# Start-up reworked (first modulation matmuls, RMS sums, first hidden tile, issue-order gates), and the early weight splits for the MLP up-projection widened

A Trainium2 kernel in Tile, reviewed for correctness before it was run.

## The reference

~~~python
import math
import jax, jax.numpy as jnp
from jax import lax
import numpy as np
D_MODEL = 2048
BATCH = 1
SEQ = 256
DEPTH = 1
A_HEADS = 8
A_EXPAND = 128
A_HEAD_V = 128
A_WIDTH = A_HEADS * A_EXPAND
A_CHUNK = 16
B_GROUPS = ((128, 1), (512, 4), (2048, 16))
B_HEADS_PER_GROUP = 4
B_HEADS = B_HEADS_PER_GROUP * len(B_GROUPS)
B_HEAD_DIM = 64
B_WIDTH = B_HEADS * B_HEAD_DIM
B_OUT = B_HEADS_PER_GROUP * B_HEAD_DIM
C_WIDTH = 768
C_KERNEL = 31
REL_BUCKETS = 32
REL_MAX_DIST = 2048
D_FF = 4 * D_MODEL
N_BRANCH = 3
IN_SPLITS = (A_WIDTH, A_WIDTH, A_HEADS * A_HEAD_V, A_HEADS * A_HEAD_V,
             B_WIDTH, B_WIDTH, B_WIDTH, C_WIDTH, C_WIDTH)
IN_WIDTH = sum(IN_SPLITS)
EPS = 1e-6
MASK_VALUE = -1e30
TINY = 1e-30
kernel_name = "hybrid_hgrn2_dilated_conformer_block"
def rms_norm(x, w):
    xf = x.astype(jnp.float32)
    y = xf * lax.rsqrt(jnp.mean(xf * xf, axis=-1, keepdims=True) + EPS)
    return (y * w).astype(x.dtype)
def layer_norm(x, g, b):
    xf = x.astype(jnp.float32)
    mu = jnp.mean(xf, axis=-1, keepdims=True)
    var = jnp.mean(jnp.square(xf - mu), axis=-1, keepdims=True)
    return ((xf - mu) * lax.rsqrt(var + EPS) * g + b).astype(x.dtype)
def split_cols(a, sizes):
    idx = [int(v) for v in np.cumsum(sizes)[:-1]]
    return jnp.split(a, idx, axis=-1)
def hgrn2_mixer(q_pre, f_pre, inp, og, lb, norm_w):
    f32 = jnp.float32
    Bsz, S, _ = q_pre.shape
    H, K, V, C = A_HEADS, A_EXPAND, A_HEAD_V, A_CHUNK
    N = S // C
    def chunks(a, d):
        return a.astype(f32).reshape(Bsz, N, C, H, d).transpose(0, 3, 1, 2, 4)
    lb = jnp.maximum(lb.astype(f32), 0.0).reshape(H, K)[None, :, None, None, :]
    z = chunks(f_pre, K)
    log_f = jnp.logaddexp(jnp.log(lb + TINY), jnp.log1p(-lb) + jax.nn.log_sigmoid(z))
    k = (1.0 - lb) * jax.nn.sigmoid(-z)
    q = jax.nn.silu(chunks(q_pre, K))
    v = chunks(inp, V)
    b = jnp.cumsum(log_f, axis=3)
    causal = jnp.tril(jnp.ones((C, C), bool))
    decay = jnp.exp(jnp.where(causal[:, :, None],
                              b[..., :, None, :] - b[..., None, :, :], MASK_VALUE))
    attn = jnp.einsum('bhntk,bhntsk,bhnsk->bhnts', q, decay, k)
    o = jnp.einsum('bhnts,bhnsv->bhntv', attn, v)
    b_last = b[..., -1, :]
    delta = jnp.einsum('bhnck,bhncv->bhnkv', k * jnp.exp(b_last[..., None, :] - b), v)
    def step(state, xs):
        dec, dlt = xs
        return dec[..., None] * state + dlt, state
    _, s_prev = lax.scan(step, jnp.zeros((Bsz, H, K, V), f32),
                         (jnp.moveaxis(jnp.exp(b_last), 2, 0), jnp.moveaxis(delta, 2, 0)))
    s_prev = jnp.moveaxis(s_prev, 0, 2)
    o = o + jnp.einsum('bhnck,bhnkv->bhncv', q * jnp.exp(b), s_prev)
    o = o.transpose(0, 2, 3, 1, 4).reshape(Bsz, S, H, V)
    o = rms_norm(o, norm_w) * jax.nn.silu(og.astype(f32).reshape(Bsz, S, H, V))
    return o.reshape(Bsz, S, H * V).astype(q_pre.dtype)
def t5_bucket(dist):
    exact = REL_BUCKETS // 2
    d = jnp.maximum(dist, 1).astype(jnp.float32)
    large = exact + (jnp.log(d / exact) / math.log(REL_MAX_DIST / exact)
                     * (REL_BUCKETS - exact)).astype(jnp.int32)
    return jnp.where(dist < exact, dist, jnp.clip(large, exact, REL_BUCKETS - 1))
def dilated_window_group(q, k, v, bias_tab, window, dil):
    f32 = jnp.float32
    Bsz, S, H, Dh = q.shape
    J = window // dil
    Q = J
    L = S // dil
    nb = -(-L // Q)
    Lp = nb * Q
    def strided(a):
        a = a.reshape(Bsz, L, dil, H, Dh).transpose(0, 2, 1, 3, 4)
        return jnp.pad(a, ((0, 0), (0, 0), (0, Lp - L), (0, 0), (0, 0)))
    def band(a):
        a = jnp.pad(a, ((0, 0), (0, 0), (Q, 0), (0, 0), (0, 0))).reshape(Bsz, dil, nb + 1, Q, H, Dh)
        return jnp.concatenate([a[:, :, :-1], a[:, :, 1:]], axis=3)
    qb = strided(q).reshape(Bsz, dil, nb, Q, H, Dh)
    kb, vb = band(strided(k)), band(strided(v))
    steps = jnp.arange(Q)[:, None] + Q - jnp.arange(2 * Q)[None, :]
    key_pos = jnp.arange(nb)[:, None] * Q + jnp.arange(2 * Q)[None, :] - Q
    valid = ((steps >= 0) & (steps <= J))[None] & (key_pos >= 0)[:, None, :]
    bias = bias_tab[t5_bucket(jnp.clip(steps, 0, J) * dil)].transpose(2, 0, 1)
    logits = (jnp.einsum('brnqhd,brnkhd->brnhqk', qb, kb).astype(f32) * (Dh ** -0.5)
              + bias.astype(f32))
    logits = jnp.where(valid[None, None, :, None], logits, MASK_VALUE)
    m = jnp.max(logits, axis=-1, keepdims=True)
    p = jnp.exp(logits - m)
    z = jnp.sum(p, axis=-1, keepdims=True)
    o = jnp.einsum('brnhqk,brnkhd->brnqhd', p / z, vb.astype(f32))
    lse = (m + jnp.log(z))[..., 0]
    o = o.reshape(Bsz, dil, Lp, H, Dh)[:, :, :L].transpose(0, 2, 1, 3, 4).reshape(Bsz, S, H, Dh)
    lse = (lse.transpose(0, 1, 2, 4, 3).reshape(Bsz, dil, Lp, H)[:, :, :L]
           .transpose(0, 2, 1, 3).reshape(Bsz, S, H))
    return o, lse
def dilated_attention_mixer(q, k, v, rel_bias):
    Bsz, S, _ = q.shape
    shp = (Bsz, S, B_HEADS, B_HEAD_DIM)
    q, k, v = q.reshape(shp), k.reshape(shp), v.reshape(shp)
    outs, lses = [], []
    for g, (window, dil) in enumerate(B_GROUPS):
        hs = slice(g * B_HEADS_PER_GROUP, (g + 1) * B_HEADS_PER_GROUP)
        o, lse = dilated_window_group(q[:, :, hs], k[:, :, hs], v[:, :, hs],
                                      rel_bias[:, hs], window, dil)
        outs.append(o)
        lses.append(lse)
    alpha = jax.nn.softmax(jnp.stack(lses, axis=0), axis=0)
    out = jnp.sum(alpha[..., None] * jnp.stack(outs, axis=0), axis=0)
    return out.reshape(Bsz, S, B_OUT).astype(q.dtype)
def conv_module(a, gate, conv_w, conv_b, ln_g, ln_b):
    u = a * jax.nn.sigmoid(gate)
    y = lax.conv_general_dilated(u, conv_w[:, None, :], window_strides=(1,),
                                 padding=((C_KERNEL - 1, 0),),
                                 dimension_numbers=('NWC', 'WIO', 'NWC'),
                                 feature_group_count=C_WIDTH) + conv_b
    return jax.nn.silu(layer_norm(y, ln_g, ln_b))
def setup_inputs(seed: int = 0) -> dict:
    key = jax.random.key(seed)
    ks = jax.random.split(key, 26)
    f32 = jnp.float32
    def nrm(k, shape, scale):
        return jax.random.normal(k, shape, f32) * scale
    D = D_MODEL
    return {
        "x": nrm(ks[0], (BATCH, SEQ, D), 1.0),
        "c": nrm(ks[1], (BATCH, D), 1.0),
        "rel_bias": nrm(ks[2], (REL_BUCKETS, B_HEADS), 0.5),
        "hgrn_lb_logits": nrm(ks[3], (DEPTH, A_WIDTH), 1.0),
        "w_ada": nrm(ks[4], (DEPTH, D, 6 * D), 0.3 * D ** -0.5),
        "b_ada": nrm(ks[5], (DEPTH, 6 * D), 0.02),
        "mix_norm_pre": 1.0 + nrm(ks[6], (DEPTH, D), 0.05),
        "mix_norm_post": 1.0 + nrm(ks[7], (DEPTH, D), 0.05),
        "w_in": nrm(ks[8], (DEPTH, D, IN_WIDTH), D ** -0.5),
        "w_gate": nrm(ks[9], (DEPTH, D, N_BRANCH * D), D ** -0.5),
        "b_gate": nrm(ks[10], (DEPTH, N_BRANCH * D), 0.02),
        "hgrn_norm_w": 1.0 + nrm(ks[11], (DEPTH, A_HEAD_V), 0.05),
        "conv_w": nrm(ks[12], (DEPTH, C_KERNEL, C_WIDTH), C_KERNEL ** -0.5),
        "conv_b": nrm(ks[13], (DEPTH, C_WIDTH), 0.02),
        "conv_ln_g": 1.0 + nrm(ks[14], (DEPTH, C_WIDTH), 0.05),
        "conv_ln_b": nrm(ks[15], (DEPTH, C_WIDTH), 0.02),
        "w_a_out": nrm(ks[16], (DEPTH, A_HEADS * A_HEAD_V, D), (A_HEADS * A_HEAD_V) ** -0.5),
        "w_b_out": nrm(ks[17], (DEPTH, B_OUT, D), B_OUT ** -0.5),
        "w_c_out": nrm(ks[18], (DEPTH, C_WIDTH, D), C_WIDTH ** -0.5),
        "w_o": nrm(ks[19], (DEPTH, D, D), D ** -0.5),
        "mlp_norm_pre": 1.0 + nrm(ks[20], (DEPTH, D), 0.05),
        "mlp_norm_post": 1.0 + nrm(ks[21], (DEPTH, D), 0.05),
        "w_up": nrm(ks[22], (DEPTH, D, D_FF), D ** -0.5),
        "w_down": nrm(ks[23], (DEPTH, D_FF, D), D_FF ** -0.5),
    }
def reference(x, c, rel_bias, hgrn_lb_logits, w_ada, b_ada, mix_norm_pre, mix_norm_post,
              w_in, w_gate, b_gate, hgrn_norm_w, conv_w, conv_b, conv_ln_g, conv_ln_b,
              w_a_out, w_b_out, w_c_out, w_o, mlp_norm_pre, mlp_norm_post, w_up, w_down):
    Bsz, S, D = x.shape
    sm = jax.nn.softmax(hgrn_lb_logits.astype(jnp.float32), axis=0)
    lower_bounds = jnp.cumsum(sm, axis=0) - sm[0]
    c_act = jax.nn.silu(c)
    for l in range(DEPTH):
        mod = c_act @ w_ada[l] + b_ada[l]
        sh1, sc1, g1, sh2, sc2, g2 = jnp.split(mod[:, None, :], 6, axis=-1)
        h = rms_norm(x, mix_norm_pre[l]) * (1.0 + sc1) + sh1
        a_q, a_f, a_i, a_g, b_q, b_k, b_v, c_a, c_g = split_cols(h @ w_in[l], IN_SPLITS)
        ya = hgrn2_mixer(a_q, a_f, a_i, a_g, lower_bounds[l], hgrn_norm_w[l])
        yb = dilated_attention_mixer(b_q, b_k, b_v, rel_bias)
        yc = conv_module(c_a, c_g, conv_w[l], conv_b[l], conv_ln_g[l], conv_ln_b[l])
        gates = jax.nn.sigmoid(h @ w_gate[l] + b_gate[l]).reshape(Bsz, S, N_BRANCH, D)
        merged = (gates[:, :, 0] * (ya @ w_a_out[l])
                  + gates[:, :, 1] * (yb @ w_b_out[l])
                  + gates[:, :, 2] * (yc @ w_c_out[l]))
        x = x + g1 * rms_norm(merged @ w_o[l], mix_norm_post[l])
        h = rms_norm(x, mlp_norm_pre[l]) * (1.0 + sc2) + sh2
        y = jnp.square(jax.nn.relu(h @ w_up[l])) @ w_down[l]
        x = x + g2 * rms_norm(y, mlp_norm_post[l])
    return x
_drawn_inputs = setup_inputs
def setup_inputs(seed=0):
    import zlib
    import numpy as np
    out = dict(_drawn_inputs(seed))
    spreads = {}
    factors = {'rel_bias': 8.653,
     'mix_norm_pre': 4.502,
     'mix_norm_post': 5.817,
     'b_gate': 8.0,
     'hgrn_norm_w': 8.0,
     'conv_b': 43.276,
     'conv_ln_g': 53.994,
     'conv_ln_b': 200.0,
     'mlp_norm_pre': 5.399,
     'mlp_norm_post': 5.914}
    for name, (base, spread) in spreads.items():
        noise = np.random.default_rng([zlib.crc32(name.encode()), seed]).standard_normal(out[name].shape)
        drawn = base * np.exp(spread * noise) if base else spread * noise
        out[name] = __import__('jax').numpy.asarray(drawn.astype(out[name].dtype))
    for name, factor in factors.items():
        out[name] = (out[name] * factor).astype(out[name].dtype)
    return out
~~~

## The kernel before

This version passed the check below.

Parts that the change does not touch are left out, as marked.

~~~python
from contextlib import ExitStack
import numpy as np
import concourse.bass as bass
import concourse.tile as tile
from concourse import mybir
from concourse._compat import with_exitstack
F32 = mybir.dt.float32
F32R = mybir.dt.float32r
I32 = mybir.dt.int32
U8 = mybir.dt.uint8
AF = mybir.ActivationFunctionType
ALU = mybir.AluOpType
AX = mybir.AxisListType
PSUM = bass.MemoryType.PSUM
DRAM = bass.MemoryType.DRAM
P = 128
D = 2048
S = 256
KT = D // P
EPS = 1e-6
TINY = 1e-30
NEG = -1e30
U0 = 13
CH_STEPS = 2
CH_COST = 0.5
STRIPS = [[0], [1, 2], [3, 4], [5, 6, 7]]
BLS = 0.4
GRP = 4
LEAD = 0
B_V = 1.4
B_G = 1.2
B_P = 1.0
LA = 5
SA = 4
W0 = 32
WG = 1.25
WG2 = 1.25
WP = 0.6
WO = 1.2
VEC = {}
_o = 0
for _n, _w in (("c", 16), ("lb", 8), ("b1", 32), ("b2", 32), ("bg1", 16), ("bg2", 16),
               ("n1", 16), ("n2", 16), ("np1", 16), ("np2", 16), ("bg", 48), ("cw", 186), ("cb", 6), ("lng", 6), ("lnb", 6),
               ("hw", 1)):
    VEC[_n] = (_o, _o + _w)
    _o += _w
NVEC = _o
@with_exitstack
def hybrid_block(ctx: ExitStack, tc: tile.TileContext, a, out, dbg=None):
    nc = tc.nc
    dbg = dbg or {}
    cst = ctx.enter_context(tc.tile_pool(name="cst", bufs=1))
    s4p = ctx.enter_context(tc.tile_pool(name="s4p", bufs=1))
    wp = ctx.enter_context(tc.tile_pool(name="wp", bufs=1))
    sm = ctx.enter_context(tc.tile_pool(name="sm", bufs=1))
    dram = ctx.enter_context(tc.tile_pool(name="dram", bufs=1, space=DRAM))
    psg = ctx.enter_context(tc.tile_pool(name="psg", bufs=3, space=PSUM))
    psm = ctx.enter_context(tc.tile_pool(name="psm", bufs=2, space=PSUM))
# ... lines 59 to 63 left out
    def s4(shape, dt=F32):
        return s4p.tile(shape, dt, tag="s4", name=nm("s4"), bufs=NS4)
    NS2 = 9
    def s2(shape, dt=F32):
        return sm.tile(shape, dt, tag="s2", name=nm("s2"), bufs=NS2)
    def small(shape, tag, bufs=2, dt=F32):
        return sm.tile(shape, dt, tag=tag, name=nm(tag), bufs=bufs)
    def bank():
        return psm.tile([P, 512], F32, tag="m", name=nm("m"))
    def dump(name, ap):
        if name in dbg:
            nc.sync.dma_start(dbg[name], ap)
    vec = cst.tile([P, NVEC], F32, name="vec")
    nc.sync.dma_start(vec, a["vec"])
    def V(n):
        lo, hi = VEC[n]
        return vec[:, lo:hi]
    ident = cst.tile([P, P], F32, name="ident")
    ones = cst.tile([P, P], F32, name="ones")
    masks = cst.tile([P, 7, 64], U8, name="masks")
    raw_n, hi_n, lo_n = 6, 6, 6
    def load(src, shape):
        t = wp.tile(shape, F32, tag="raw", name=nm("raw"), bufs=raw_n)
        nc.sync.dma_start(t, src.rearrange("p (a b) -> p a b", a=shape[1]))
        return t
    gate = []
    def split(raw, shape, eng=None, extra=False):
        if extra:
            h, l = s4(shape, F32R), s4(shape, F32R)
        else:
            h = wp.tile(shape, F32R, tag="hi", name=nm("hi"), bufs=hi_n)
            l = wp.tile(shape, F32R, tag="lo", name=nm("lo"), bufs=lo_n)
        with ExitStack() as st:
            for g in gate:
                st.enter_context(tc.issue_after(g))
            nc.scalar.copy(h, raw)
            (eng or nc.vector).tensor_sub(l, raw, h.bitcast(F32))
        return h, l
    chain = []
    filler = []
    def add_side(prio, gen, fill=False):
        q = filler if fill else chain
        q.append((prio, len(q), gen))
        q.sort(key=lambda e: e[:2])
    def step(q):
        while q:
            try:
                return next(q[0][2])
            except StopIteration:
                q.pop(0)
        return None
    def work(budget):
        if budget <= 0:
            return
        for _ in range(CH_STEPS):
            c = step(chain)
            if c is None:
                break
            budget -= c * CH_COST
        while budget > 0:
            c = step(filler)
            if c is None:
                break
            budget -= c
        while budget > 0 and not filler:
            c = step(chain)
            if c is None:
                break
            budget -= c
    class Job:
        def __init__(self, src, shape, fn, ada=False, budget=1.3, keep=0, wait=False, lo_eng=None, extra=False):
            self.src, self.shape, self.fn, self.ada, self.budget = src, shape, fn, ada, budget
            self.keep = keep
            self.wait = wait
            self.lo_eng = lo_eng
            self.extra = extra
            self.raw = self.hl = None
    ahead = []
    def run(jobs, la=5, sa=3):
        n = len(jobs)
        nl = ns = 0
        for i, j in enumerate(jobs):
            while nl < n and nl <= i + la and sum(jobs[k].hl is None for k in range(max(i, 0), nl)) < raw_n:
                jobs[nl].raw = load(jobs[nl].src, jobs[nl].shape)
                nl += 1
            def one_ahead():
                nonlocal ns, nl
                while jobs[ns].ada:
                    ns += 1
                while nl <= ns:
                    jobs[nl].raw = load(jobs[nl].src, jobs[nl].shape)
                    nl += 1
                jobs[ns].hl = split(jobs[ns].raw, jobs[ns].shape, jobs[ns].lo_eng, jobs[ns].extra)
                ns += 1
            ahead[:] = [one_ahead]
            while ns < nl and ns <= i + sa:
                if not jobs[ns].ada:
                    live = sum(jobs[k].hl is not None and not jobs[k].extra and (k >= i or k + jobs[k].keep >= i) for k in range(max(0, i - 12), ns))
                    if live >= hi_n and not jobs[ns].extra or jobs[ns].wait and ns > i:
                        break
                    one_ahead()
                else:
                    ns += 1
            if j.ada:
                j.fn(j.raw)
                j.hl = ()
            else:
                j.fn(*j.hl)
            work(j.budget)
    def rsqrt(dst, src, scale, shape):
        if shape[1] > 8:
            v, y, t = s2(shape), s2(shape, I32), s2(shape)
        else:
            v, y, t = small(shape, "rv", bufs=1), small(shape, "ry", bufs=1, dt=I32), small(shape, "rt", bufs=1)
        nc.vector.tensor_scalar(v, src, scale, EPS, op0=ALU.mult, op1=ALU.add)
        nc.vector.tensor_scalar(y, v.bitcast(I32), 1, None, op0=ALU.logical_shift_right)
        nc.vector.tensor_scalar(y, y, -1.0, float(0x5F3759DF), op0=ALU.mult, op1=ALU.add)
        yf = y.bitcast(F32)
        for it in range(3):
            nc.vector.scalar_tensor_tensor(t, yf, -0.5, yf, op0=ALU.mult, op1=ALU.mult)
            nc.vector.tensor_mul(t, t, v)
            nc.vector.scalar_tensor_tensor(dst if it == 2 else yf, t, 1.5, yf, op0=ALU.add, op1=ALU.mult)
    epst = cst.tile([P, 1], F32, name="epst")
    nc.gpsimd.memset(epst, EPS)
    def rsqrt_col(dst, parts, scale):
        sc, v, t = small([P, 1], "rc", bufs=4), small([P, 1], "rc", bufs=4), small([P, 1], "rc", bufs=4)
        nc.vector.tensor_reduce(sc, parts, axis=AX.X, op=ALU.add)
        with tc.issue_after(st_ln[0].ins):
            nc.scalar.activation(t, sc, AF.Ln, scale=scale, bias=epst)
        nc.vector.tensor_scalar(v, sc, scale, EPS, op0=ALU.mult, op1=ALU.add)
        e = nc.scalar.activation(sc, t, AF.Exp, scale=-0.5)
        nc.vector.scalar_tensor_tensor(t, sc, -0.5, sc, op0=ALU.mult, op1=ALU.mult)
        nc.vector.tensor_mul(t, t, v)
        nc.vector.scalar_tensor_tensor(dst, t, 1.5, sc, op0=ALU.add, op1=ALU.mult)
        return e.ins
    def mm_a(ps, h, l, na, ah, al, first, last, tk=None):
        t0, t1 = (0, S) if tk is None else (tk * P, (tk + 1) * P)
        bk = ps if isinstance(ps, list) else [ps[:, 0, :], ps[:, 1, :]]
        head = first and tk != 1
        for i in range(na):
            f, e = head and i == 0, last and i == na - 1
            x, y = ah[i][:, t0:t1], al[i][:, t0:t1]
            for j in range(h.shape[2] // P):
                o = bk[j // 2][:, (j % 2) * S + t0:(j % 2) * S + t1]
                w = slice(j * P, (j + 1) * P)
                b0, b1 = j % 2 == 0, j % 2 == 1
                nc.tensor.matmul(o, h[:, i, w], x, start=f and b0, stop=False, skip_group_check=True)
                nc.tensor.matmul(o, h[:, i, w], y, start=False, stop=False, skip_group_check=True)
                nc.tensor.matmul(o, l[:, i, w], x, start=False, stop=e and b1, skip_group_check=True)
    def mm_b(ps, h, l, na, ah, al, first, last, tts=(0, 1)):
        n = h.shape[2]
        for i in range(na):
            f, e = first and i == 0, last and i == na - 1
            for t in tts:
                o = ps[t][:, :n] if isinstance(ps, list) else ps[:, t, :n]
                tk = slice(t * P, (t + 1) * P)
                nc.tensor.matmul(o, ah[i][:, tk], h[:, i, :], start=f, stop=False)
                nc.tensor.matmul(o, ah[i][:, tk], l[:, i, :], start=False, stop=False)
                nc.tensor.matmul(o, al[i][:, tk], h[:, i, :], start=False, stop=e)
    def ps_unit():
        return psg.tile([P, 2, 512], F32, tag="g", name=nm("g"))
    cact = cst.tile([P, 16], F32, name="cact")
    nc.scalar.activation(cact, V("c"), AF.Sigmoid)
    nc.vector.tensor_mul(cact, cact, V("c"))
    cbc = []
    def bcast_cols(ps, cols, n):
        for j in range(n):
            nc.tensor.matmul(ps[:, j * P:(j + 1) * P], cols[:, j:j + 1].to_broadcast([P, P]), ident, start=True, stop=True)
    def make_cbc():
        for q in range(2):
            cbc.append(s4([P, 1024]))
            ps = ps_unit().rearrange("p a b -> p (a b)")
            bcast_cols(ps, cact[:, 8 * q:8 * q + 8], 8)
            nc.scalar.copy(cbc[q], ps)
    def ada_jobs(ct0, n, finish, budget=0.0):
        st = {}
        def fn(raw, q):
            if q == 0:
                st["p"] = small([P, 2 * n], "adap", bufs=3)
            raw = raw[:, 0, :]
            nc.vector.scalar_tensor_tensor(raw, raw, 1.0, cbc[q % 2], op0=ALU.mult, op1=ALU.mult,
                                           accum_out=st["p"][:, q:q + 1])
            if q == 2 * n - 1:
                t = small([P, n], "adat", bufs=3)
                nc.vector.tensor_reduce(t, st["p"].rearrange("p (c h) -> p c h", h=2), axis=AX.X, op=ALU.add)
                finish(t)
        return [Job(a["wada"][ct0 * 2 + q], [P, 1, 1024], lambda r, q=q: fn(r, q), ada=True, budget=budget)
                for q in range(2 * n)]
    def ada_pe_jobs(finish):
        st = {}
        def fn(raw, ch):
            if ch == 0:
                st["ps"] = bank()
            for i in range(2):
                kt = 2 * ch + i
                g = kt % 4
                nc.tensor.matmul(st["ps"][32 * g:32 * g + 32, :], cact[:, kt:kt + 1].to_broadcast([P, 32]), raw[:, i, :],
                                 start=kt < 4, stop=kt >= 12, skip_group_check=True)
            if ch == 3:
                make_cbc()
            if ch == 7:
                acc = s2([P, 512])
                nc.scalar.mul(acc, st["ps"], 1.0 / 32)
                ps = bank()
                for j in range(4):
                    nc.tensor.matmul(ps[:, j:j + 1], acc[:, j * P:(j + 1) * P], ones[:, 0:1], start=True, stop=True)
                t = small([P, 4], "adat", bufs=3)
                nc.vector.tensor_copy(t.rearrange("p (k s) -> p s k", s=2), ps[:, 0:4].rearrange("p (s k) -> p s k", s=2))
                finish(t)
        return [Job(a["wada0"][ch], [P, 2, 512], lambda r, ch=ch: fn(r, ch), ada=True, budget=0.0) for ch in range(8)]
    def mod_cols(t, kt, dst, b, nw):
        d = dst[:, 2 * kt:2 * kt + 4]
        nc.vector.tensor_add(d, t, V(b)[:, 2 * kt:2 * kt + 4])
        sc = d.rearrange("p (k s) -> p k s", s=2)[:, :, 0]
        nc.vector.scalar_tensor_tensor(sc, sc, 1.0, V(nw)[:, kt:kt + 2], op0=ALU.add, op1=ALU.mult)
    mod1 = cst.tile([P, 32], F32, name="mod1")
    mod2 = cst.tile([P, 32], F32, name="mod2")
    xT = []
    hT = []
    def load_x():
        for q in range(4):
            t = s4([P, 4, S])
            nc.sync.dma_start(t, a["xT"][:, q * 4:(q + 1) * 4, :])
            xT.append(t)
        pu = ps_unit()
        ps, rb = pu[:, 0, :], pu[:, 1, :]
        for q in range(4):
            sq = s4([P, 4, S])
            nc.scalar.activation(sq, xT[q], AF.Square)
            rd = s2([P, S])
            nc.vector.tensor_reduce(rd, sq.rearrange("p k s -> p s k"), axis=AX.X, op=ALU.add)
            if q:
                nc.vector.tensor_add(rd, rd, tot)
            tot = rd
        for t in range(2):
            nc.tensor.matmul(ps[:, t:t + 1], tot[:, t * P:(t + 1) * P], ones[:, 0:1], start=True, stop=True)
        r = small([P, 2], "xr", bufs=1)
        rsqrt(r, ps[:, 0:2], 1.0 / D, [P, 2])
        bcast_cols(rb, r, 2)
        for q in range(4):
            nc.vector.tensor_mul(xT[q], xT[q], rb[:, None, :S].to_broadcast([P, 4, S]))
    def make_h(t, j):
        mod_cols(t, 2 * j, mod1, "b1", "n1")
        t = s4([P, 2, 2, S], F32R)
        f = s2([P, 2, S])
        if j == 0:
            for kt in range(2):
                sc, sh = mod1[:, 2 * kt:2 * kt + 1], mod1[:, 2 * kt + 1:2 * kt + 2]
                nc.scalar.activation(t[:, 0, kt], xT[0][:, kt, :], AF.Identity, scale=sc, bias=sh)
                nc.vector.tensor_scalar(f[:, kt, :], xT[0][:, kt, :], sc, sh, op0=ALU.mult, op1=ALU.add)
                nc.vector.tensor_sub(t[:, 1, kt], f[:, kt, :], t[:, 0, kt].bitcast(F32))
            hT.append(t)
            return
        for i in range(2):
            kt = 2 * j + i
            nc.scalar.activation(f[:, i, :], xT[kt // 4][:, kt % 4, :], AF.Identity,
                                 scale=mod1[:, 2 * kt:2 * kt + 1], bias=mod1[:, 2 * kt + 1:2 * kt + 2])
        nc.scalar.copy(t[:, 0], f)
        nc.vector.tensor_sub(t[:, 1], f, t[:, 0].bitcast(F32))
        hT.append(t)
    def h_hi(kt):
        return hT[kt // 2][:, 0, kt % 2, :]
    def h_lo(kt):
        return hT[kt // 2][:, 1, kt % 2, :]
    acc0 = [None] * U0
    pst = {}
    def start_job(u, s, ch, nch, kt0):
        last_strip = s == len(STRIPS) - 1
        def fn(h, l):
            if (u, s, ch) == (0, 2, 0):
                bias_load()
            if ch == 0 and (u > 0 or s == 0):
                pst[u] = ps_unit() if u > 0 else [bank(), bank()]
            ps = pst[u]
            kts = [kt0 + 2 * ch, kt0 + 2 * ch + 1]
            mm = mm_a if u < 10 else mm_b
            mm(ps, h, l, 2, [h_hi(k) for k in kts], [h_lo(k) for k in kts], ch == 0 and (u > 0 or s == 0),
               ch == nch - 1 and (u > 0 or last_strip))
            if u == 0:
                if ch == nch - 1 and last_strip:
                    acc0[0] = s4([P, 4, S])
                    for q in range(2):
                        nc.scalar.copy(acc0[0][:, 2 * q:2 * q + 2, :].rearrange("p a b -> p (a b)"), ps[q])
                    after_start(0)
                return
            if ch == nch - 1:
                if s == 0:
                    acc0[u] = s4([P, 4, S] if u < 10 else [P, 2, 512])
                    nc.scalar.copy(acc0[u].rearrange("p a b -> p (a b)"), ps.rearrange("p a b -> p (a b)"))
                else:
                    av = acc0[u].rearrange("p a b -> p (a b)")
# ... lines 355 to 357 left out
        src = a["w1"][u * 8 + kt0 // 2 + ch] if u < 10 else a["wv"][(u - 10) * 8 + kt0 // 2 + ch]
        return Job(src, [P, 2, 512], fn, budget=BLS if last_strip else 0.0)
    yv = [None] * 3
    ycT = [None] * 3
    def conv_gen(i):
# ... lines 363 to 371 left out
        for k in range(31):
            for j in range(2):
                ct = 2 * i + j
                w = V("cw")[:, ct * 31 + k:ct * 31 + k + 1]
                if k == 0:
                    nc.vector.tensor_scalar(y[:, j, :], u[:, j, 0:S], w, V("cb")[:, ct:ct + 1], op0=ALU.mult, op1=ALU.add)
                else:
                    nc.vector.scalar_tensor_tensor(y[:, j, :], u[:, j, k:k + S], w, y[:, j, :],
                                                   op0=ALU.mult, op1=ALU.add)
            yield 0.8
    def ln_gen():
        CW = 768
        ps = bank()
        for i in range(3):
            for j in range(2):
                nc.tensor.matmul(ps[:, :S], ones, yv[i][:, j, :], start=i + j == 0, stop=i == 2 and j == 1)
        mean = s2([P, S])
        nc.scalar.mul(mean, ps[:, :S], 1.0 / CW)
        yield 0.1
        ps2 = bank()
        for i in range(3):
            nc.vector.tensor_sub(yv[i], yv[i], mean[:, None, :].to_broadcast([P, 2, S]))
            sq = s4([P, 2, S])
            nc.scalar.activation(sq, yv[i], AF.Square)
            for j in range(2):
                nc.tensor.matmul(ps2[:, :S], ones, sq[:, j, :], start=i + j == 0, stop=i == 2 and j == 1)
# ... lines 398 to 419 left out
    omlb = cst.tile([P, 8], F32, name="omlb")
    lbt = cst.tile([P, 8], F32, name="lbt")
# ... lines 422 to 433 left out
    def hgrn_prep(half):
        F = s4([P, 4, S])
        Q = s4([P, 4, S])
        K = s4([P, 4, S])
# ... lines 438 to 459 left out
    def hgrn_levels(half):
        F, Q, K = hg[half]
        A = s4([P, 2, 4, P])
# ... lines 463 to 472 left out
        TT = s4([P, 1024])
        T, toff = F, 0
        for lv in range(7):
# ... lines 476 to 495 left out
            if lv < 6:
# ... lines 497 to 499 left out
                T = T2
# ... lines 501 to 507 left out
        O = s4([P, 2, 512])
# ... lines 509 to 530 left out
    def hgrn_out(half):
        O = hg[half]
# ... lines 533 to 553 left out
    bsc = dram.tile([12, 384], F32, name="bias_scratch")
    brep = dram.tile([12, P, 384], F32, name="bias_rows")
# ... lines 556 to 588 left out
    def attn_gen(slot):
# ... lines 590 to 599 left out
        for tt in range(2):
            n = P * (tt + 1)
            L = s4([P, 3, n])
# ... lines 603 to 617 left out
            for g in range(3):
# ... lines 619 to 622 left out
                for sb in range(nsb):
                    nc.tensor.transpose(pt_ps[:, q * P:(q + 1) * P], L[:, g, sb * P:(sb + 1) * P], ident)
                    q += 1
                if g == 2 or tt == 1 and g == 1:
                    nc.scalar.copy(pT[:, :q, :].rearrange("p a b -> p (a b)"), pt_ps[:, :q * P])
                    g0 = 0 if (tt == 0 or g == 1) else 2
                    for x in range(q):
# ... lines 630 to 633 left out
                    yield 0.1
        rz = small([P, 2], "z", bufs=2)
        nc.vector.reciprocal(rz, z)
        for tt in range(2):
            nc.vector.tensor_scalar(yb["t"][:, tt, slot * 64:(slot + 1) * 64], pso[:, tt * 64:(tt + 1) * 64],
                                    rz[:, tt:tt + 1], None, op0=ALU.mult)
        yield 0.4
        if slot == 3:
            ps = bank()
            for j in range(2):
                for tt in range(2):
                    nc.tensor.transpose(ps[:, j * S + tt * P:j * S + (tt + 1) * P], yb["t"][:, tt, j * P:(j + 1) * P], ident)
            t = s4([P, 2, 2, S], F32R)
            psv = ps.rearrange("p (a b) -> p a b", a=2)
            nc.scalar.copy(t[:, 0], psv)
            nc.vector.tensor_sub(t[:, 1], psv, t[:, 0].bitcast(F32))
            ybT.append(t)
            dump("yb", t[:, 0].bitcast(F32).rearrange("p a b -> p (a b)"))
            yield 0.6
    def after_start(u):
# ... lines 654 to 656 left out
        if u < 3:
            add_side(6 + u, conv_gen(u), True)
            if u == 2:
                add_side(9, ln_gen(), True)
        elif u >= 10:
            vt[u - 10] = acc0[u]
            v_ready(u - 10)
    def v_ready(u):
        if u == 1:
            lower_bounds()
            attn_bias(0)
            for sl in range(4):
                add_side(0, attn_gen(sl))
        if u == 2:
            add_side(1, hgrn_prep(0))
            add_side(2, hgrn_levels(0))
        if u == 4:
            add_side(3, hgrn_out(0))
            add_side(4, hgrn_prep(1))
            add_side(4, hgrn_levels(1))
        if u == 5:
            add_side(5, hgrn_out(1))
    nc.scalar.dma_start(ones, a["ones"])
    nc.scalar.dma_start(ident, a["ident"])
    load_x()
    jobs = ada_pe_jobs(lambda t: make_h(t, 0))
    sj, due = [], {}
    for s, st in enumerate(STRIPS):
        uc = [(u, ch) for ch in range(len(st)) for u in range(GRP)]
        uc += [(u, ch) for u in range(GRP, U0) for ch in range(len(st))]
        for u, ch in uc:
            due.setdefault(st[ch], len(sj) - LEAD)
            sj.append(start_job(u, s, ch, len(st), 2 * st[0]))
    aj = sum([ada_jobs(4 * j, 4, lambda t, j=j: make_h(t, j)) for j in range(1, 8)], [])
    pos = []
    at, j0 = 0.0, 0
    while j0 < 7:
        j1 = max(range(j0 + 1, 8), key=lambda j: (j - j0) / (due[j] - at))
        pos += [at + (due[j1] - at) * k / (8 * (j1 - j0)) for k in range(8 * (j1 - j0))]
        at, j0 = due[j1], j1
    for i, g in enumerate(sj):
        jobs.append(g)
        while aj and pos[0] < i + 1:
            jobs.append(aj.pop(0))
            pos.pop(0)
    def v_job(u, ch, half):
        nch = 4 if half else 8
        nk = 4 if half else 2
        def fn(h, l):
            if ch == 0:
                pst["v"] = ps_unit()
            kts = [ch * nk + i for i in range(nk)]
            mm_b(pst["v"], h, l, nk, [h_hi(k) for k in kts], [h_lo(k) for k in kts], ch == 0, ch == nch - 1)
            if ch == nch - 1:
                n = 256 if half else 512
                vt[u] = s4([P, 2, n])
                nc.scalar.copy(vt[u], pst["v"][:, :, :n])
                dump(f"v{u}", vt[u].rearrange("p a b -> p (a b)"))
                v_ready(u)
        return Job(a["wv"][u * 8 + ch], [P, nk, 256] if half else [P, 2, 512], fn, budget=B_V)
    for u in range(U0 - 10, 5):
        jobs += [v_job(u, ch, False) for ch in range(8)]
    jobs += [v_job(5, ch, True) for ch in range(4)]
    gates = {}
    st_ln = []
    def gate_job(b, n, ch):
        def fn(h, l):
            if ch == 0:
                pst["gt"] = ps_unit()
            kts = [2 * ch, 2 * ch + 1]
            mm_a(pst["gt"], h, l, 2, [h_hi(k) for k in kts], [h_lo(k) for k in kts], ch == 0, ch == 7)
            if ch == 7:
                gates[b, n] = s4([P, 4, S])
                for j in range(4):
                    c = b * 16 + n * 4 + j
                    g = nc.scalar.activation(gates[b, n][:, j, :], pst["gt"][:, j // 2, (j % 2) * S:(j % 2 + 1) * S],
                                             AF.Sigmoid, bias=V("bg")[:, c:c + 1])
                if (b, n) == (2, 3):
                    with tc.issue_after(g.ins):
                        st_ln.append(nc.scalar.preload_act_table_set("natural_log_exp_and_others"))
        return Job(a["wg"][(b * 4 + n) * 8 + ch], [P, 2, 512], fn, budget=B_G)
    G1 = [None] * 4
    G2 = [None] * 4
    gsc = {n: dram.tile([16, P], F32, name=f"{n}_scratch") for n in ("np1", "np2")}
    def g_finish(G, i, b, nw):
        def row_gen(t):
            for _ in range(G_WAIT):
                yield 0.0
            ps = bank()
            nc.tensor.matmul(ps[0:4, 0:P], t, ident, start=True, stop=True)
            tr = s2([4, P])
            nc.vector.tensor_copy(tr, ps[0:4, 0:P])
            G[i] = s2([P, 512])
            d = gsc[nw]
            nc.gpsimd.dma_start(d[4 * i:4 * i + 4, :], tr)
            nc.gpsimd.dma_start(G[i], bass.AP(tensor=d.tensor, offset=d[4 * i:4 * i + 1, :].offset, ap=[[0, P], [1, 512]]))
# ... lines 753 to 759 left out
    G_WAIT = 4
# ... lines 761 to 769 left out
    def proj_job(n, ki):
        b = 0 if ki < 4 else (1 if ki == 4 else 2)
        first, last = ki in (0, 4, 5), ki in (3, 4, 7)
        def fn(h, l):
            if first:
                pst["pj"] = ps_unit()
# ... lines 776 to 795 left out
    ss1 = cst.tile([P, 2, 4], F32, name="ss1")
    ss2 = cst.tile([P, 2, 4], F32, name="ss2")
    r1 = cst.tile([P, 2], F32, name="r1")
    r2 = cst.tile([P, 2], F32, name="r2")
    TAIL = 6
    dg = {}
    diag = [cst.tile([P, P], F32, name=f"diag{t}") for t in range(2)]
    def post_o(n, tts):
        ps = pst["o"]
        for t in tts:
            p = ps[t] if n == 3 else ps[:, t, :]
            jk = s2([P, 512])
            nc.scalar.activation(jk, p, AF.Square, accum_out=ss1[:, t, n:n + 1])
            if n == 3:
                rsqrt_col(r1[:, t:t + 1], ss1[:, t, :], 1.0 / D)
            nc.vector.tensor_mul(x2[n][:, t, :], p, G1[n])
    h2 = []
    def norm_x2(t):
        for n in range(4):
            nc.vector.scalar_tensor_tensor(x2[n][:, t, :], x2[n][:, t, :], r1[:, t:t + 1], xr[n][:, t, :],
                                           op0=ALU.mult, op1=ALU.add)
            jk = s2([P, 512])
            nc.scalar.activation(jk, x2[n][:, t, :], AF.Square, accum_out=ss2[:, t, n:n + 1])
            if n % 2:
                yield
        e = rsqrt_col(r2[:, t:t + 1], ss2[:, t, :], 1.0 / D)
        dg[t] = [e, nc.vector.tensor_scalar(diag[t], ident, r2[:, t:t + 1], None, op0=ALU.mult).ins]
        yield
    def make_h2(t, n):
        tk = slice(t * P, (t + 1) * P)
        ps = bank()
        for k in range(4):
            nc.tensor.matmul(ps[:, k * P:(k + 1) * P], x2[n][:, t, k * P:(k + 1) * P], diag[t], start=True, stop=True)
        f = s2([P, 4, P])
        for k in range(4):
            kt = 4 * n + k
            if k % 2:
                nc.scalar.activation(f[:, k, :], ps[:, k * P:(k + 1) * P], AF.Identity,
                                     scale=mod2[:, 2 * kt:2 * kt + 1], bias=mod2[:, 2 * kt + 1:2 * kt + 2])
            else:
                nc.vector.tensor_scalar(f[:, k, :], ps[:, k * P:(k + 1) * P], mod2[:, 2 * kt:2 * kt + 1],
                                        mod2[:, 2 * kt + 1:2 * kt + 2],
                                        op0=ALU.mult, op1=ALU.add)
        if t == 0:
            h2.extend([s4([P, 2, 2, S], F32R), s4([P, 2, 2, S], F32R)])
        for q in range(2):
            h = h2[2 * n + q]
            fq = f[:, 2 * q:2 * q + 2, :]
            nc.scalar.copy(h[:, :, 0, tk], fq)
            nc.vector.tensor_sub(h[:, :, 1, tk], fq, h[:, :, 0, tk].bitcast(F32))
    xr = [None] * 4
    hold = []
    late = []
    x2d = dram.tile([P, 2, D], F32, name="x2_scratch")
    def o_job(n, ch):
        def mm(h, l, c, tts):
            kts = [2 * c, 2 * c + 1]
            mm_b(pst["o"], h, l, 2, [mhl[k // 4][0][:, k % 4, :] for k in kts],
                 [mhl[k // 4][1][:, k % 4, :] for k in kts], c == 0, c == 7, tts)
        def fn(h, l):
            if ch == 0:
                pst["o"] = [ps_unit()[:, 0, :], ps_unit()[:, 1, :]] if n == 3 else ps_unit()
                x2[n] = s4([P, 2, 512])
                xr[n] = s4([P, 2, 512])
                nc.gpsimd.dma_start(xr[n], a["x"][:, :, n * 512:(n + 1) * 512])
            if n < 3 or ch < 8 - TAIL:
                mm(h, l, ch, (0, 1))
                if ch == 7:
                    post_o(n, (0, 1))
                return
            hold.append((h, l, ch))
            if ch == 7:
                for e in hold:
                    mm(*e, (0,))
                post_o(n, (0,))
                for _ in norm_x2(0):
                    pass
                for e in hold:
                    mm(*e, (1,))
                gate[:] = dg[0]
                g = None
                for x in SEQ:
                    if x == "p":
                        post_o(n, (1,))
                        g = norm_x2(1)
                    elif x == "g":
                        next(g)
                    elif x == "a":
                        ahead[0]()
                    else:
                        make_h2(0, int(x))
                for _ in g:
                    pass
                gate.clear()
                for q in range(4):
                    late.append(q)
                for i in range(4):
                    nc.gpsimd.dma_start(x2d[:, :, i * 512:(i + 1) * 512], x2[i])
                for i in range(4):
                    dump(f"x2{i}", x2[i].rearrange("p a b -> p (a b)"))
        return Job(a["wo"][n * 8 + ch], [P, 2, 512], fn, keep=7 - ch if n == 3 and ch >= 8 - TAIL else 0)
    oj = [o_job(n, ch) for n in range(4) for ch in range(8)]
    uT = [None] * 16
    UHOLD = 8
    EX = 2
    G20 = 16
    SEQ = "0a1p2agg3aagaa"
    UPOOL = (4, 5, 6, 7)
    uhl = {}
    def get_u(q):
        if q < 16 and q not in uhl:
            uh = s4([P, 4, S], F32R)
            ul = s4([P, 4, S], F32R)
            nc.scalar.copy(uh, uT[q])
            nc.vector.tensor_sub(ul, uT[q], uh.bitcast(F32))
            uhl[q] = (uh, ul)
    uhold = []
    def up0_job(ch):
        def fn(h, l):
            if ch == 0:
                pst["u"] = ps_unit()
            def mm(h, l, c, tts):
                mm_b(pst["u"], h, l, 2, [h2[c][:, k, 0, :] for k in range(2)], [h2[c][:, k, 1, :] for k in range(2)],
                     c == 0, c == 7, tts)
            if ch < UHOLD:
                mm(h, l, ch, (0,))
                uhold.append((h, l, ch))
                if ch == UHOLD - 1:
                    for q in late:
# ... lines 925 to 929 left out
            if ch == 7:
# ... lines 931 to 933 left out
                for q in range(2):
                    ps = bank()
                    for j in range(2):
                        for t in range(2):
                            nc.tensor.transpose(ps[:, j * S + t * P:j * S + (t + 1) * P],
                                                uv[:, t, (2 * q + j) * P:(2 * q + j + 1) * P], ident)
                    nc.scalar.activation(uT[0][:, 2 * q:2 * q + 2, :], ps.rearrange("p (a b) -> p a b", a=2), AF.Square)
        return Job(a["wu0"][ch], [P, 2, 512], fn, keep=UHOLD - 1 - ch if ch < UHOLD else 0,
                   wait=EX <= ch < UHOLD, lo_eng=nc.gpsimd if ch in UPOOL else None, extra=ch < EX)
    def up_job(v, ch):
        def fn(h, l):
            if ch == 0:
                pst["u"] = ps_unit()
            ps = pst["u"]
            for i in range(4):
                xy = h2[2 * ch + i // 2][:, i % 2]
                f, e = ch == 0 and i == 0, ch == 3 and i == 3
                for j in range(2):
                    w = slice(j * P, (j + 1) * P)
                    nc.tensor.matmul(ps[:, j, :], h[:, i, w], xy.rearrange("p a b -> p (a b)"), start=f, stop=False,
                                     skip_group_check=True)
                    nc.tensor.matmul(ps[:, j, 0:S], l[:, i, w], xy[:, 0, :], start=False, stop=e, skip_group_check=True)
            if (v, ch) == (31, 0):
                get_u(0)
            if ch == 3:
                if v % 2 == 0:
                    uT[v // 2] = s4([P, 4, S])
                uv = uT[v // 2][:, 2 * (v % 2):2 * (v % 2) + 2, :]
                y = s2([P, 2, S])
                nc.scalar.copy(y, ps[:, :, S:])
                nc.vector.tensor_add(uv, ps[:, :, 0:S], y)
# ... lines 965 to 995 left out
    ss3 = cst.tile([P, 2, 4], F32, name="ss3")
    r3 = cst.tile([P, 2], F32, name="r3")
    NT = 6
# ... lines 999 to 1013 left out
    def down_job(kt, hf):
        def mm(h, l, kt, n, tts):
            uh, ul = uhl[kt // 4]
            w = slice((n % 2) * 512, (n % 2 + 1) * 512)
            for t in tts:
# ... lines 1019 to 1022 left out
                nc.tensor.matmul(o, ul[:, kt % 4, tk], h[:, 0, w], start=False, stop=kt == 63)
        def fn(h, l):
            c = kt * 2 + hf
            if c % 8 == 0:
# ... lines 1027 to 1069 left out
def _chunks(w, kt=2, cols=512):
    K, N = w.shape
# ... lines 1072 to 1119 left out
def kernel(**inputs):
# ... lines 1121 to 1124 left out
    aps = {k: nc.dram_tensor(k, v.shape, mybir.dt.from_np(v.dtype), kind="ExternalInput").ap() for k, v in arrays.items()}
    out = nc.dram_tensor("out", (S, D), F32, kind="ExternalOutput").ap()
# ... lines 1127 to 1131 left out
~~~

## The change

The change shortens the kernel's start by loading the first modulation weights straight into `s4` tiles and interleaving their matmuls with the RMS-norm sums, the broadcast of the norm factor and the making of `hT[0]`. Explicit `issue_after` edges keep later vector and scalar work from getting ahead of that critical chain, and the other modulation columns start a few jobs later through `ADA_AT`. At the mixer-to-MLP boundary, five up-projection chunks instead of two are split early into `s4` tiles. The remaining splits then come after the four `make_h2(0, n)` calls and move from GpSimd to the vector engine.

~~~diff
--- before.py
+++ after.py
@@ -26,8 +26,9 @@
 STRIPS = [[0], [1, 2], [3, 4], [5, 6, 7]]
 BLS = 0.4
 GRP = 4
 LEAD = 0
+ADA_AT = 3.0
 B_V = 1.4
 B_G = 1.2
 B_P = 1.0
 LA = 5
@@ -86,8 +87,9 @@
         t = wp.tile(shape, F32, tag="raw", name=nm("raw"), bufs=raw_n)
         nc.sync.dma_start(t, src.rearrange("p (a b) -> p a b", a=shape[1]))
         return t
     gate = []
+    gate2 = []
     def split(raw, shape, eng=None, extra=False):
         if extra:
             h, l = s4(shape, F32R), s4(shape, F32R)
         else:
@@ -97,8 +99,10 @@
             for g in gate:
                 st.enter_context(tc.issue_after(g))
             nc.scalar.copy(h, raw)
             (eng or nc.vector).tensor_sub(l, raw, h.bitcast(F32))
+        if gate2:
+            gate[:] = gate2
         return h, l
     chain = []
     filler = []
     def add_side(prio, gen, fill=False):
@@ -224,95 +228,124 @@
         return psg.tile([P, 2, 512], F32, tag="g", name=nm("g"))
     cact = cst.tile([P, 16], F32, name="cact")
     nc.scalar.activation(cact, V("c"), AF.Sigmoid)
     nc.vector.tensor_mul(cact, cact, V("c"))
+    h0 = []
     cbc = []
     def bcast_cols(ps, cols, n):
         for j in range(n):
-            nc.tensor.matmul(ps[:, j * P:(j + 1) * P], cols[:, j:j + 1].to_broadcast([P, P]), ident, start=True, stop=True)
+            m = nc.tensor.matmul(ps[:, j * P:(j + 1) * P], cols[:, j:j + 1].to_broadcast([P, P]), ident, start=True, stop=True)
+        return m.ins
     def make_cbc():
+        pss = []
         for q in range(2):
-            cbc.append(s4([P, 1024]))
-            ps = ps_unit().rearrange("p a b -> p (a b)")
-            bcast_cols(ps, cact[:, 8 * q:8 * q + 8], 8)
-            nc.scalar.copy(cbc[q], ps)
+            pss.append(ps_unit().rearrange("p a b -> p (a b)"))
+            bcast_cols(pss[q], cact[:, 8 * q:8 * q + 8], 8)
+        return pss
     def ada_jobs(ct0, n, finish, budget=0.0):
         st = {}
         def fn(raw, q):
             if q == 0:
                 st["p"] = small([P, 2 * n], "adap", bufs=3)
             raw = raw[:, 0, :]
-            nc.vector.scalar_tensor_tensor(raw, raw, 1.0, cbc[q % 2], op0=ALU.mult, op1=ALU.mult,
-                                           accum_out=st["p"][:, q:q + 1])
+            with tc.issue_after(h0[1]):
+                nc.vector.scalar_tensor_tensor(raw, raw, 1.0, cbc[q % 2], op0=ALU.mult, op1=ALU.mult,
+                                               accum_out=st["p"][:, q:q + 1])
             if q == 2 * n - 1:
                 t = small([P, n], "adat", bufs=3)
                 nc.vector.tensor_reduce(t, st["p"].rearrange("p (c h) -> p c h", h=2), axis=AX.X, op=ALU.add)
                 finish(t)
         return [Job(a["wada"][ct0 * 2 + q], [P, 1, 1024], lambda r, q=q: fn(r, q), ada=True, budget=budget)
                 for q in range(2 * n)]
-    def ada_pe_jobs(finish):
-        st = {}
-        def fn(raw, ch):
-            if ch == 0:
-                st["ps"] = bank()
+    def ada_pe():
+        raws = []
+        for ch in range(8):
+            t = s4([P, 2, 512])
+            nc.sync.dma_start(t, a["wada0"][ch].rearrange("p (a b) -> p a b", a=2))
+            raws.append(t)
+        ps = bank()
+        def tile_of(ch):
             for i in range(2):
                 kt = 2 * ch + i
                 g = kt % 4
-                nc.tensor.matmul(st["ps"][32 * g:32 * g + 32, :], cact[:, kt:kt + 1].to_broadcast([P, 32]), raw[:, i, :],
-                                 start=kt < 4, stop=kt >= 12, skip_group_check=True)
-            if ch == 3:
-                make_cbc()
-            if ch == 7:
-                acc = s2([P, 512])
-                nc.scalar.mul(acc, st["ps"], 1.0 / 32)
-                ps = bank()
-                for j in range(4):
-                    nc.tensor.matmul(ps[:, j:j + 1], acc[:, j * P:(j + 1) * P], ones[:, 0:1], start=True, stop=True)
-                t = small([P, 4], "adat", bufs=3)
-                nc.vector.tensor_copy(t.rearrange("p (k s) -> p s k", s=2), ps[:, 0:4].rearrange("p (s k) -> p s k", s=2))
-                finish(t)
-        return [Job(a["wada0"][ch], [P, 2, 512], lambda r, ch=ch: fn(r, ch), ada=True, budget=0.0) for ch in range(8)]
+                m = nc.tensor.matmul(ps[32 * g:32 * g + 32, :], cact[:, kt:kt + 1].to_broadcast([P, 32]), raws[ch][:, i, :],
+                                     start=kt < 4, stop=kt >= 12, skip_group_check=True)
+            return m.ins
+        def finish():
+            acc = s2([P, 512])
+            c = nc.scalar.mul(acc, ps, 1.0 / 32)
+            gate[:] = [c.ins]
+            pt = bank()
+            for j in range(4):
+                nc.tensor.matmul(pt[:, j:j + 1], acc[:, j * P:(j + 1) * P], ones[:, 0:1], start=True, stop=True)
+            t = small([P, 4], "adat", bufs=3)
+            nc.vector.tensor_copy(t.rearrange("p (k s) -> p s k", s=2), pt[:, 0:4].rearrange("p (s k) -> p s k", s=2))
+            return t
+        return tile_of, finish
     def mod_cols(t, kt, dst, b, nw):
         d = dst[:, 2 * kt:2 * kt + 4]
         nc.vector.tensor_add(d, t, V(b)[:, 2 * kt:2 * kt + 4])
         sc = d.rearrange("p (k s) -> p k s", s=2)[:, :, 0]
-        nc.vector.scalar_tensor_tensor(sc, sc, 1.0, V(nw)[:, kt:kt + 2], op0=ALU.add, op1=ALU.mult)
+        return nc.vector.scalar_tensor_tensor(sc, sc, 1.0, V(nw)[:, kt:kt + 2], op0=ALU.add, op1=ALU.mult)
     mod1 = cst.tile([P, 32], F32, name="mod1")
     mod2 = cst.tile([P, 32], F32, name="mod2")
     xT = []
     hT = []
-    def load_x():
+    def begin():
         for q in range(4):
             t = s4([P, 4, S])
             nc.sync.dma_start(t, a["xT"][:, q * 4:(q + 1) * 4, :])
             xT.append(t)
+        tile_of, finish = ada_pe()
+        pss = make_cbc()
         pu = ps_unit()
         ps, rb = pu[:, 0, :], pu[:, 1, :]
+        tot = None
         for q in range(4):
             sq = s4([P, 4, S])
-            nc.scalar.activation(sq, xT[q], AF.Square)
-            rd = s2([P, S])
-            nc.vector.tensor_reduce(rd, sq.rearrange("p k s -> p s k"), axis=AX.X, op=ALU.add)
-            if q:
-                nc.vector.tensor_add(rd, rd, tot)
-            tot = rd
-        for t in range(2):
-            nc.tensor.matmul(ps[:, t:t + 1], tot[:, t * P:(t + 1) * P], ones[:, 0:1], start=True, stop=True)
+            e = nc.scalar.activation(sq, xT[q], AF.Square)
+            nc.vector.tensor_add(sq[:, 0:2, :], sq[:, 0:2, :], sq[:, 2:4, :])
+            if tot is not None:
+                nc.vector.tensor_add(sq[:, 0:2, :], sq[:, 0:2, :], tot[:, 0:2, :])
+            tot = sq
+        with tc.issue_after(e.ins):
+            for q in range(2):
+                cbc.append(s4([P, 1024]))
+                nc.scalar.copy(cbc[q], pss[q])
+        tile_of(0)
+        e = tile_of(1)
+        with tc.issue_after(e):
+            for t in range(2):
+                for k in range(2):
+                    m = nc.tensor.matmul(ps[:, t:t + 1], tot[:, k, t * P:(t + 1) * P], ones[:, 0:1], start=k == 0, stop=k == 1)
         r = small([P, 2], "xr", bufs=1)
         rsqrt(r, ps[:, 0:2], 1.0 / D, [P, 2])
-        bcast_cols(rb, r, 2)
-        for q in range(4):
+        with tc.issue_after(m.ins):
+            for ch in range(2, 5):
+                e = tile_of(ch)
+        with tc.issue_after(e):
+            e = bcast_cols(rb, r, 2)
+        for q in range(3):
             nc.vector.tensor_mul(xT[q], xT[q], rb[:, None, :S].to_broadcast([P, 4, S]))
+        with tc.issue_after(e):
+            for ch in range(5, 8):
+                tile_of(ch)
+        make_h(finish(), 0)
+        gate.append(h0[2])
+        gate2[:] = h0[:2]
+        with tc.issue_after(h0[1]):
+            nc.vector.tensor_mul(xT[3], xT[3], rb[:, None, :S].to_broadcast([P, 4, S]))
     def make_h(t, j):
-        mod_cols(t, 2 * j, mod1, "b1", "n1")
+        mi = mod_cols(t, 2 * j, mod1, "b1", "n1")
         t = s4([P, 2, 2, S], F32R)
         f = s2([P, 2, S])
         if j == 0:
             for kt in range(2):
                 sc, sh = mod1[:, 2 * kt:2 * kt + 1], mod1[:, 2 * kt + 1:2 * kt + 2]
-                nc.scalar.activation(t[:, 0, kt], xT[0][:, kt, :], AF.Identity, scale=sc, bias=sh)
+                e = nc.scalar.activation(t[:, 0, kt], xT[0][:, kt, :], AF.Identity, scale=sc, bias=sh)
                 nc.vector.tensor_scalar(f[:, kt, :], xT[0][:, kt, :], sc, sh, op0=ALU.mult, op1=ALU.add)
-                nc.vector.tensor_sub(t[:, 1, kt], f[:, kt, :], t[:, 0, kt].bitcast(F32))
+                d = nc.vector.tensor_sub(t[:, 1, kt], f[:, kt, :], t[:, 0, kt].bitcast(F32))
+            h0[:] = [e.ins, d.ins, mi.ins]
             hT.append(t)
             return
         for i in range(2):
             kt = 2 * j + i
@@ -331,8 +364,10 @@
         last_strip = s == len(STRIPS) - 1
         def fn(h, l):
             if (u, s, ch) == (0, 2, 0):
                 bias_load()
+            gate.clear()
+            gate2.clear()
             if ch == 0 and (u > 0 or s == 0):
                 pst[u] = ps_unit() if u > 0 else [bank(), bank()]
             ps = pst[u]
             kts = [kt0 + 2 * ch, kt0 + 2 * ch + 1]
@@ -677,10 +712,10 @@
         if u == 5:
             add_side(5, hgrn_out(1))
     nc.scalar.dma_start(ones, a["ones"])
     nc.scalar.dma_start(ident, a["ident"])
-    load_x()
-    jobs = ada_pe_jobs(lambda t: make_h(t, 0))
+    begin()
+    jobs = []
     sj, due = [], {}
     for s, st in enumerate(STRIPS):
         uc = [(u, ch) for ch in range(len(st)) for u in range(GRP)]
         uc += [(u, ch) for u in range(GRP, U0) for ch in range(len(st))]
@@ -688,9 +723,9 @@
             due.setdefault(st[ch], len(sj) - LEAD)
             sj.append(start_job(u, s, ch, len(st), 2 * st[0]))
     aj = sum([ada_jobs(4 * j, 4, lambda t, j=j: make_h(t, j)) for j in range(1, 8)], [])
     pos = []
-    at, j0 = 0.0, 0
+    at, j0 = ADA_AT, 0
     while j0 < 7:
         j1 = max(range(j0 + 1, 8), key=lambda j: (j - j0) / (due[j] - at))
         pos += [at + (due[j1] - at) * k / (8 * (j1 - j0)) for k in range(8 * (j1 - j0))]
         at, j0 = due[j1], j1
@@ -864,8 +899,10 @@
                     post_o(n, (0, 1))
                 return
             hold.append((h, l, ch))
             if ch == 7:
+                for _ in range(EX - SA):
+                    ahead[0]()
                 for e in hold:
                     mm(*e, (0,))
                 post_o(n, (0,))
                 for _ in norm_x2(0):
@@ -896,12 +933,12 @@
         return Job(a["wo"][n * 8 + ch], [P, 2, 512], fn, keep=7 - ch if n == 3 and ch >= 8 - TAIL else 0)
     oj = [o_job(n, ch) for n in range(4) for ch in range(8)]
     uT = [None] * 16
     UHOLD = 8
-    EX = 2
+    EX = 5
     G20 = 16
-    SEQ = "0a1p2agg3aagaa"
-    UPOOL = (4, 5, 6, 7)
+    SEQ = "01pg2g3agaa"
+    UPOOL = ()
     uhl = {}
     def get_u(q):
         if q < 16 and q not in uhl:
             uh = s4([P, 4, S], F32R)
~~~

## The check

The check is the build for the chip, then a run in the instruction-level simulator with its race detector on. The run must end, and the outputs must be finite and agree with the reference within bounds. The ways it can end:

A. it passes
B. a data race: two accesses to the same memory (SBUF, PSUM or DRAM) that nothing orders, a PSUM bank conflict among them
C. a semaphore race: a wait that different increments can meet, or an increment or clear that is not ordered with a wait and can change what the wait sees
D. deadlock or hang: instructions wait on each other for ever, whether the build finds the cycle, the simulator stops, or the run times out
E. NaN or inf turns up in an output or on the way
F. wrong values: finite, but they differ from the reference by more than the check allows
G. a read of memory that was never written or still holds another tile's data, or an access out of bounds
H. the build refuses the kernel: no space, an operand or instruction that the hardware rules do not allow, or a check of the builder such as low-precision accumulation
I. the chip stops the program with an error

## The review, before the run

**Issue-order edges (cycles).** The longest chain in `begin` starts with `tile_of(0)` and `tile_of(1)`, then the four sum matmuls, `rsqrt`, and `bcast_cols(rb, r, 2)`. It goes on with `tile_of(5..7)`, `finish`, `mod_cols`, and the `make_h` subtraction `h0[1]`.
- `tile_of(2..4)` sits between the sums and the broadcast.
- The `xT[3]` multiply and all `ada_jobs` vector operations hang behind `h0[1]`, and nothing in the chain reads them.
- The first split waits on `c.ins` and `mi.ins`, and later ones on `e.ins` and `d.ins`. None of these needs a split.
- Every edge points backwards in the code, so there is no cycle. The edges only order issue; Tile still tracks the data dependencies.

**Gates.** `gate[:] = gate2` copies the list. Every `start_job` runs `gate.clear()` and `gate2.clear()`, so `gate2` is empty when `o_job` sets `gate[:] = dg[0]`.

**PSUM at the start.**
- `psg` has three units: `pss[0]`, `pss[1]` and `pu`. The `cbc` copies free the first two, and the `xT[3]` multiply frees the third.
- `psm` has two banks, `ps` and `pt`. Both are read out before unit 0 takes two.
- The sums use `start=k == 0, stop=k == 1`, column after column in one bank. By the PSUM page of the Trainium skill, a start clears bits over the bank but not data, so column 0 survives the start for column 1. The same-bank order holds under Tile.
- `rb` is in the other bank of `pu`.
- The four quadrant groups in the modulation bank keep their old flags.

**Values.** `sq[0:2] += sq[2:4]` plus `tot[0:2]` leaves two slices, and both enter the matmul, so all 16 k-tiles are summed. `xT[0..2]` are scaled before `make_h(…, 0)`. `xT[3]` is scaled before any ada job reads it.

**`s4` slots at the start.** There are 4 `xT`, 8 raws, 4 `sq`, 2 `cbc` and 1 `hT`, which makes 19. The later strips already hold 12 `acc0`, 8 `hT` and 2 `cbc`, so 19 fits.

**Ada schedule.** `due` is 0, 13, 17, 39, 43, 65, 69, 73. From `at = 3`, the best `j1` is 2 and positions are `3 + 14k/16`. Group 1 ends at 9.125, before job 13. Group 2 ends at 16.125 and lands after job 16, before job 17 reads `hT[2]`. From 17 on the positions are unchanged.

**Split count at the boundary.** At the last `o_job`, `SA = 4` has already split up-projection chunks 0 to 3; `extra` bypasses the `hi_n` limit. `EX - SA` gives one `ahead`, chunk 4. `SEQ = "01pg2g3agaa"` has three `a`, chunks 5 to 7, after the held `wo` matmuls for both halves, so their six `hi`/`lo` slots can free. Its three `g` match the three yields of `norm_x2(1)`.

**`s4` slots at the boundary: the place deserving the least trust.** `NS4` is in a left-out line.
- Before the second token half: 10 extras, `x2[0..2]`, 4 `xr`, 6 `mhl` (`mhl[0]` is finished after chunk 1), and 2 `cbc` if still needed. That is 25, and `x2[3]` makes 26.
- If this exceeds `NS4`, the blocked first writes wait for `mhl`. The held matmuls for half 1 need neither the extras nor `x2[3]`, so they run and release it.
- Next come 10 extras, 4 `x2`, 4 `xr`, 2 `cbc` and `h2` growing to 8. `xr` is freed by `norm_x2(1)`, which needs no `h2`.
- The set that must coexist is 10 + 4 + 8 + 2 = 24, or 22 without `cbc`.
- The up stage already needs 8 `h2` beside 15 or 16 `uT`. With 18 `wp` tiles of 4 KiB and 9 `s2` tiles of 2 KiB, the usable size on the skill's SBUF page leaves room for about 27 `s4` slots. This should fit.

**Hardware rules.** No VectorE operation added here has two PSUM inputs, and GpSimd does not touch PSUM. `raws` are 1024 floats, so the `s4` size does not grow. Moving the low-part subtraction to VectorE computes the same difference.

**Numerics.** Only the order of the square sum changes.

Chances: A 88, B 1, C 1, D 5, E 0.5, F 1.5, G 1, H 2, I 0.

Forecast: A

## The result

The version passed the check. It also gave the right result on a Trainium2 chip.

## Why

The run ended, the values agreed and the race detector found nothing, so every suspicion in the review is closed by result. The lines shown explain most of them.

**Sums in one PSUM bank.** The new sums are written `for t in range(2): for k in range(2):` with `start=k == 0, stop=k == 1`. Column 0 receives both of its matmuls before column 1 issues its start. By the Trainium skill's PSUM page, a start clears the written-bits of the bank in the quadrants it writes, but leaves data alone. So column 0 keeps its finished sum. With the two loops swapped, column 1's start would clear column 0's bits, and column 0's second matmul would overwrite instead of add. On a chip, the RMS factor of the first 128 tokens would then come from half the features (not run).

**Partial sums.** `sq[:, 0:2, :]` takes in `sq[:, 2:4, :]` and then the previous `tot`. Both remaining slices go into the matmul as `tot[:, k, ...]`. Dropping the `k` loop would lose half the features (not run).

**Issue edges.** Each `issue_after` in `begin` names an instruction that stands earlier in the code. The `xT[3]` multiply and the `ada_jobs` operations are put behind `h0[1]`, and nothing leading to `h0[1]` reads their results. Between the first three `xT` multiplies and the gated one stand the matmuls of `tile_of(5)` to `tile_of(7)`, which read no `xT`, and `make_h(finish(), 0)`, which of the four reads `xT[0]` alone.

**Schedule of the modulation jobs.** With `ADA_AT = 3.0`, the first segment spreads 16 jobs over `3 + 14k/16`. The last position is 16.125, so that job is appended after start job 16. Start job 17 is the first to read `hT[2]`. A later placement would index `hT` past its end while the kernel is built (not run).

**Split count.** Five extras, four from `SA` and one from `for _ in range(EX - SA)`, plus three `a` in `SEQ` make the eight up-projection chunks. The three `a` stand after `mm(*e, (1,))`, the last reader of the six held `hi`/`lo` pairs. The three `g` match the three yields of `norm_x2(1)`; a fourth `next(g)` would raise `StopIteration` (not run).

**`s4` slots at the boundary.** The extras must live until the second token half of the up-projection. Counted in code order, they therefore stand beside 4 `x2` and 8 `h2`: 10 + 4 + 8 = 22, or 24 if the two `cbc` tiles are still needed.

The unchanged up stage gives a floor. `uT[v // 2] = s4([P, 4, S])` at `v` = 30 makes the sixteenth `uT`, while `v` = 31 still has to read all 8 `h2`. That is 24 tiles in code order. But the first write of the sixteenth `uT` may wait while the matmuls of `v` = 31 run in another of the three `psg` units and free `h2` tiles, so 23 slots may do there. With 22 slots, the blocked fifteenth `uT` would hold up the units of `v` = 28 to 30, and `v` = 31 could get none. The earlier version passed, so there are at least 23 slots, provided no `uT` is released earlier in a line left out.

A larger `EX` is the slip that could hurt. With `EX = 8`, the code-order count is 16 + 4 + 8 = 28, or 30 if the two `cbc` tiles are still needed. In code order, the waiter is a first write of an `h2` tile in `make_h2(0, n)`. The holders are extras split earlier, whose last readers are the second-half up matmuls, later in code. Those matmuls read `h2`, so with too few slots neither side could move. The exact limit may be below 28, since `make_h2(1, n)` can run early and free `x2[n]` before the last `h2` tile is written (not run).

**Not settled.** `NS4`, the last uses of `cbc`, the lines that make `mhl`, and the lines that consume `uhold` are left out. The pass shows that the slots suffice, but not by how many.

## On a chip

The interleaved sums that rely on the written-bits are all TensorE matmuls, which by the PSUM skill page start and complete in program order. The same page says that a mistake in the start flags gives wrong numbers and no error. For this version a run on a Trainium2 chip is also reported with the right result, which agrees with the simulator but does not cover every timing.

## The review in hindsight

The forecast was right. The steps that decided it were the counts: the modulation positions ending at 16.125 before job 17, the split and yield counts in `SEQ`, and "The set that must coexist is 10 + 4 + 8 + 2 = 24". The check that column 0 survives column 1's start was also right and named the correct rule.

One step could have been pressed further. "The up stage already needs 8 `h2` beside 15 or 16 `uT`" was fair, but the review did not turn it into a floor and fell back on an estimate of "about 27" slots from the size of SBUF. The line `uT[v // 2] = s4([P, 4, S])` at `v` = 30, with `h2` still to be read at `v` = 31, gives 16 in code order, and 15 once the matmuls of `v` = 31 are allowed to run first. Barring an earlier release in lines left out, that is a floor of 23 from a version that had passed. It covers the review's need of 22 without `cbc` more firmly than the size estimate; the 24 with `cbc` would still rest on that estimate. `NS4` itself stands in a line left out, so the remaining uncertainty was fair.

## What to carry to other kernels

When a change makes tiles live longer in a shared pool, count what must coexist at the worst point, and compare it with a peak that the unchanged code of a passing version needs in every order the scheduler may choose, not only in code order. When two sums share a PSUM bank and quadrant, check that each finishes before the next one's start, because the start clears the written-bits of the whole bank there. For added issue-order edges, check that each points backwards in the code and that nothing on the chain before its target needs the instruction held back.
